# A change to a kernel

A Trainium2 kernel in raw Bass. Each change is traced through the code before it is run; then its result is given, and at the end why.

## The inputs

From the reference program:

~~~python
D_MODEL = 1024
BATCH = 1
SEQ = 512
DEPTH = 4
CHUNK = 64
N_META = 16
N_MIXERS = 3
N_POOL_LAYERS = (DEPTH + 2) // 3
N_DIFF_LAYERS = (DEPTH + 1) // 3
N_CONV_LAYERS = DEPTH // 3
POOL_WINDOWS = (2, 4, 8, 16)
POOL_GROUP = D_MODEL // len(POOL_WINDOWS)
DA_HEADS = 8
DA_HEAD_DIM = D_MODEL // (2 * DA_HEADS)
Q_BLOCK = 128
REL_BUCKETS = 32
REL_MAX_DIST = 128
CONV_WIDTH = 31
FFN_HIDDEN = ((8 * D_MODEL + 3 * 256 - 1) // (3 * 256)) * 256
RMS_EPS = 1e-6
LN_EPS = 1e-5
SUBLN_EPS = 1e-5
kernel_name = 'hybrid_pool_diffattn_conformer_trunk'
_drawn_inputs = setup_inputs
def setup_inputs(seed: int = 0) -> dict:
    key = jax.random.key(seed)
    ks = jax.random.split(key, 32)
    D, F = D_MODEL, FFN_HIDDEN
    return {
        'x': _normal(ks[0], (BATCH, SEQ, D), 1.0),
        'meta_tokens': _normal(ks[1], (N_META, D), 1.0),
        'norm_mix_g': 1.0 + _normal(ks[2], (DEPTH, D), 0.05),
        'norm_ffn_g': 1.0 + _normal(ks[3], (DEPTH, D), 0.05),
        'final_norm_g': 1.0 + _normal(ks[4], (D,), 0.05),
        'rel_bias_table': _normal(ks[5], (REL_BUCKETS, DA_HEADS), 0.5),
        'pool_w': _normal(ks[6], (N_POOL_LAYERS, len(POOL_WINDOWS), POOL_GROUP, POOL_GROUP), POOL_GROUP ** -0.5),
        'pool_b': _normal(ks[7], (N_POOL_LAYERS, D), 0.02),
        'pool_scale': 0.5 + _normal(ks[8], (N_POOL_LAYERS, D), 0.05),
        'attn_w_qkv': _normal(ks[9], (N_DIFF_LAYERS, D, 3 * D), D ** -0.5),
        'attn_w_o': _normal(ks[10], (N_DIFF_LAYERS, D, D), D ** -0.5),
        'attn_lambda_q1': _normal(ks[11], (N_DIFF_LAYERS, DA_HEAD_DIM), 0.1),
        'attn_lambda_k1': _normal(ks[12], (N_DIFF_LAYERS, DA_HEAD_DIM), 0.1),
        'attn_lambda_q2': _normal(ks[13], (N_DIFF_LAYERS, DA_HEAD_DIM), 0.1),
        'attn_lambda_k2': _normal(ks[14], (N_DIFF_LAYERS, DA_HEAD_DIM), 0.1),
        'attn_subln_g': 1.0 + _normal(ks[15], (N_DIFF_LAYERS, 2 * DA_HEAD_DIM), 0.05),
        'conv_w_in': _normal(ks[16], (N_CONV_LAYERS, D, 2 * D), D ** -0.5),
        'conv_b_in': _normal(ks[17], (N_CONV_LAYERS, 2 * D), 0.02),
        'conv_dw_w': _normal(ks[18], (N_CONV_LAYERS, CONV_WIDTH, D), CONV_WIDTH ** -0.5),
        'conv_dw_b': _normal(ks[19], (N_CONV_LAYERS, D), 0.02),
        'conv_ln_g': 1.0 + _normal(ks[20], (N_CONV_LAYERS, D), 0.05),
        'conv_ln_b': _normal(ks[21], (N_CONV_LAYERS, D), 0.02),
        'conv_w_out': _normal(ks[22], (N_CONV_LAYERS, D, D), D ** -0.5),
        'conv_b_out': _normal(ks[23], (N_CONV_LAYERS, D), 0.02),
        'ffn_w_gate': _normal(ks[24], (DEPTH, D, F), D ** -0.5),
        'ffn_w_up': _normal(ks[25], (DEPTH, D, F), D ** -0.5),
        'ffn_w_down': _normal(ks[26], (DEPTH, F, D), F ** -0.5),
    }
def setup_inputs(seed=0):
    import zlib
    import numpy as np
    out = dict(_drawn_inputs(seed))
    spreads = {}
    factors = {'conv_b_in': 6.062, 'conv_dw_b': 3.624, 'conv_ln_b': 6.416, 'conv_b_out': 4.35}
    for name, (base, spread) in spreads.items():
        noise = np.random.default_rng([zlib.crc32(name.encode()), seed]).standard_normal(out[name].shape)
        drawn = base * np.exp(spread * noise) if base else spread * noise
        out[name] = __import__('jax').numpy.asarray(drawn.astype(out[name].dtype))
    for name, factor in factors.items():
        out[name] = (out[name] * factor).astype(out[name].dtype)
    return out
~~~

## The kernel

This version passes the check below. Parts that the changes do not touch are left out, as marked.

~~~python
import math
from contextlib import ExitStack
import numpy as np
import concourse.bass as bass
from concourse import mybir
F32 = mybir.dt.float32
F32R = mybir.dt.float32r
I32 = mybir.dt.int32
ALU = mybir.AluOpType
ACT = mybir.ActivationFunctionType
ds = bass.ds
P = 128
D = 1024
SEQ = 512
META = 16
TOK = META + SEQ
HALF = TOK // 2
NB = D // P
# ... lines 19 to 25 left out
TAPS = 31
TENSOR_TAPS = 13
UPAD = TAPS - 1
WINDOWS = (2, 4, 8, 16)
EDGE = max(WINDOWS)
# ... lines 31 to 38 stand in the diff
FIRST0 = BAND0 + CUT - OVER + WIDE
LOW0 = FIRST0 + CUT
BANDS = LOW0 + EDGE
QT = SEQ // P
RMS_EPS, LN_EPS, SUBLN_EPS = 1e-6, 1e-5, 1e-5
LAM_INIT = 0.8 - 0.6 * math.exp(-0.3 * 1)
SLOT = 1024
# ... lines 46 to 52 left out
SUB = SLOT // 2
# ... lines 54 to 62 left out
(ROW_MIX, ROW_FFN, ROW_POOL_B, ROW_POOL_S, ROW_CONV_IN, ROW_DW, ROW_DWB, ROW_LNG, ROW_LNB,
 ROW_CONV_OUT, ROW_SUBLN) = 0, 4, 8, 10, 12, 14, 45, 46, 47, 48, 49
ROWS = 50
# ... lines 66 to 117 left out
class Memory:
    def __init__(self, nc, ctx):
# ... lines 120 to 122 left out
        ctx.enter_context(nc.sbuf_tensor("arena", [P, words], F32))
# ... lines 124 to 131 left out
        self.ident = new("ident", [P, P])
        self.ones = new("ones", [P, P])
# ... lines 134 to 141 left out
        self.lam_s = new("lam_s", [P, 8])
        self.neg_lam = self.lam_s[:, 4:5]
        self.sub_gain = self.lam_s[:, 5:6]
# ... lines 145 to 152 left out
        self.lam_rows = new("lam_rows", [P, 4, HEAD_DIM])
        self.lam_prod = new("lam_prod", [P, HEAD_DIM])
        self.table = new("table", [HEADS, BUCKETS])
        self.rel = new("rel", [HEADS, REL_PITCH])
        self.vec_rows = new("vec_rows", [ROWS, D])
        self.x_rows = new("x_rows", [P, TILES, D])
# ... lines 159 to 233 left out
        new = Placer(nc, y_at, end)
        self.out_rows = new("out_rows", [P, QT, D])
# ... lines 236 to 242 stand in the diff
        self.rel_once_out = sem("rel_once_out")
        self.rel_out = sem("rel_out")
# ... lines 245 to 247 left out
        self.vec_zeroed = sem("vec_zeroed")
        self.vec_ready = sem("vec_ready")
# ... lines 250 to 255 stand in the diff
        self.lo_ready = sem("lo_ready")
        self.tile_used = sem("tile_used")
        self.h_ready = sem("h_ready")
# ... lines 259 to 292 left out
        self.turned = sem("turned")
# ... lines 294 to 339 left out
def wait(eng, sem, value):
    if not (isinstance(value, int) and value <= 0):
        eng.wait_ge(sem, value)
# ... lines 343 to 363 left out
def trunk(nc, a, out):
    cols, first = plan()
    tiles = len(cols)
    ctx = ExitStack()
# ... lines 368 to 373 stand in the diff
        bands_dram = nc.dram_tensor("bands_scratch", [P, 4, BANDS], F32, kind="Internal").ap()
        rel_dram = nc.dram_tensor("rel_scratch", [HEADS, P, REL_PITCH], F32, kind="Internal").ap()
        def vec_col(row, block):
            return m.vec[:, ds(block * ROWS + row, 1)]
        def blk(t, d, t0=0, n=TOK):
            return t[:, ds(d * TOK + t0, n)]
# ... lines 380 to 386 left out
        def raw_of(kind, c0, c1):
            at = 2 * SLOT * (kind == "up")
            return raw_flat[:, at + c0 * SUB:at + c1 * SUB]
        def x_blocks(low, hw):
            t = m.x_low if low else m.x_high
# ... lines 392 to 401 left out
            return 16 * (first[f"part{layer}"] // 4 + 1 + min(q // 2, MID_PARTS) + pair_of(layer, q) + 1)
        def matrix_of(layer, q, kind):
            return 2 * pair_of(layer, q) + (kind == "up")
# ... lines 405 to 415 stand in the diff
                              (ROW_LNB, "conv_ln_b"), (ROW_CONV_OUT, "conv_b_out")):
                n = a[name].shape[0]
# ... lines 418 to 424 stand in the diff
                sp.dma_start(m.w_raw[:, slot, at_col:at_col + width].rearrange("p (k c) -> p k c", k=src.shape[1]),
                             src).then_inc(raw_in[slot], 16)
            def free(off, i, per):
                if off >= SLOTS:
                    sp.wait_ge(s.lo_ready, off + i * per - SLOTS + 1)
# ... lines 430 to 435 left out
            def load_pairs(name, w0, w1, n):
                t0 = first[name]
                with sp.Fori(0, n // 2) as i:
# ... lines 439 to 441 left out
            def load_out(name, w, split, per_round):
                t0 = first[name]
                per = per_round * len(split)
                with sp.Fori(0, NB // per_round) as i:
# ... lines 446 to 450 left out
            def load_ffn(layer):
                wg, wu, wd = (a[name][layer] for name in ("ffn_w_gate", "ffn_w_up", "ffn_w_down"))
                part0, down0 = first[f"part{layer}"], first[f"down{layer}"]
                def load_product_pair(i, q):
                    f0 = HEAD_F + 2 * q
                    for slot, (w, f) in enumerate(((wg, f0 + 1), (wg, f0), (wu, f0 + 1), (wu, f0))):
                        if q in (0, 2 * MID_PARTS):
                            sp.wait_ge(s.lo_ready, i * 4 + (part0 + 2 * q + slot + 1))
                        else:
                            sp.wait_ge(s.op_lo, i * 12 + 3 * (2 * pair_of(layer, q) - 1 + slot // 2))
                        load(slot, 0, 4, columns(w, 0, D, i * (4 * P) + f * P), 0, SLOT)
                def load_part(i, j):
                    for c in range(4):
                        if j == 0:
                            free(part0 + c, 0, 4)
                        else:
                            sp.wait_ge(s.op_lo, i * 12 + 3 * (2 * pair_of(layer, 2 * j) - 1 + c // 2))
# ... lines 468 to 471 left out
                with sp.Fori(0, MID_PARTS) as i:
# ... lines 473 to 477 left out
                for d in range(NB):
                    if d < 4:
                        sp.wait_ge(s.op_lo, 3 * (2 * pair_of(layer, FFN_PAIRS) - 1 + d // 2))
# ... lines 481 to 483 left out
            load_pool("pool0", 0)
            for n, name in enumerate(("attn_lambda_q1", "attn_lambda_k1", "attn_lambda_q2", "attn_lambda_k2")):
                sp.dma_start(m.lam_rows[:, n, :], a[name].to_broadcast([P, HEAD_DIM])).then_inc(s.lam_in, 16)
            with nc.allow_non_contiguous_dma(reason="256 values, once"):
                sp.dma_start(m.table[:, :], a["rel_bias_table"].rearrange("b h -> h b")).then_inc(s.table_in, 16)
# ... lines 489 to 503 left out
            sp.wait_ge(s.tile_used, tiles)
            sp.dma_start(m.gain_rows[:, :], a["final_norm_g"].rearrange("(o n) -> o n", o=1).to_broadcast([P, D]))\
                .then_inc(s.gain_in, 16)
            for i in range(QT):
                sp.wait_ge(s.out_ready, i + 1)
                sp.dma_start(out[0, i * P:(i + 1) * P, :], m.out_rows[:, i, :]).then_inc(s.out_done, 16)
            sp.wait_ge(s.out_done, 16 * QT)
        @block.gpsimd
        def _(pool):
            pool.memset(m.vec_rows[:, :], 0.0).then_inc(s.vec_zeroed, 1)
# ... lines 514 to 545 left out
            def sum_squares(r, hn):
                wait(pool, s.token_sums, r)
                wait(pool, s.rstd_sums, spreads(r))
                if r not in SUMS_OF_SQUARES:
                    pool.wait_ge(s.h_ready, NB * hn + 1)
                pool.memset(m.sumsq[:, :], 0.0)
                pool.drain()
                with pool.Fori(0, NB) as d:
# ... lines 554 to 556 left out
                    else:
                        pool.wait_ge(s.h_ready, d + (NB * hn + 1))
# ... lines 559 to 561 left out
                    pool.tensor_tensor(m.sumsq[:, :], m.sumsq[:, :], square, ALU.add).then_inc(s.sumsq_ready, 1)
# ... lines 563 to 609 left out
            with pool.Fori(0, NB - 1) as d:
                pool.wait_ge(s.cv_ready, d + 1)
                pool.tensor_tensor(m.cv_sum[:, :], m.cv_sum[:, :], blk(m.cv, d), ALU.add).then_inc(s.cv_summed, 1)
# ... lines 613 to 621 left out
        def _(pe):
# ... lines 623 to 631 left out
            def sum_tokens(r, starts=(0, 128, 256, 384, TOK - P), bank=7):
                pe.wait_ge(s.sumsq_ready, NB * (pool_sums(r) + 1))
                for n, t in enumerate(starts):
                    if t + P > TOK:
                        pe.matmul(ps[:, bank, n:n + 1], m.sumsq[:, TOK - P:TOK], m.ones[:, 0:1], start=True, stop=True)
                    rows = min(P, TOK - t)
                    mm = pe.matmul(ps[0:rows, bank, n:n + 1], m.sumsq[:, t:t + rows], m.ones[:, 0:1], start=True,
                                   stop=True)
                mm.then_inc(s.token_sums, 1)
            def sum_squares(r, square, between=None):
                nth = SUMS_OF_PAIRS.index(r)
                for j in range(PAIRS):
# ... lines 644 to 646 left out
                    for n, t in enumerate((0, 128, 256, 384, TOK - P)):
                        mm = pe.matmul(ps[:, 7, n * PAIRS + j:n * PAIRS + j + 1], blk(square, 2 * j, t, P),
                                       m.ones[:, 0:1], start=True, stop=True)
                mm.then_inc(s.token_sums, 1)
            def spread_rstd(r):
                pe.wait_ge(s.diag_ready, spreads(r) + 1)
                for hf in range(2):
                    mm = pe.matmul(ps[:, 6 + hf, 0:HALF], m.ones[:, :], m.square[:, hf * HALF:(hf + 1) * HALF],
                                   start=True, stop=True)
                mm.then_inc(s.rstd_sums, 1)
            def pool_layer(name, which, r, yn, hn):
                t0 = first[name]
                def rows_times_weights(i):
                    base = 2 * (i % 4)
                    rows = TILE_ROWS[i]
                    if i == 3 and r not in SUMS_OF_ROWS:
                        pe.wait_ge(s.rstd_ready, r + 1)
                    if i == 4:
                        pe.wait_ge(s.z_ready, TILES * which + 1)
                    for g in range(4):
# ... lines 667 to 670 left out
                        for k in range(2):
                            at = (2 * g + k) * TOK + TILE_STARTS[i]
                            for n, (y, w) in enumerate(((m.y_hi, m.w_hi), (m.y_lo, m.w_hi), (m.y_hi, m.w_lo))):
                                mm = pe.matmul(out, y[:, at:at + rows], w[:, (t0 + g) % SLOTS, k * 256:(k + 1) * 256],
                                               start=k == 0 and n == 0, stop=k == 1 and n == 2)
                        if i == TILES - 1:
                            mm.then_inc(s.tile_used, 1)
                    if i < TILES - 1:
                        mm.then_inc(s.z_done, 1)
                pe.wait_ge(s.h_ready, NB * hn)
                if r in SUMS_OF_ROWS:
                    for i in range(TILES):
                        rows_times_weights(i)
                    pe.wait_ge(s.band_ready, 1)
                else:
                    rows_times_weights(0)
                    rows_times_weights(1)
                    sum_tokens(r, TILE_STARTS)
                    for i in range(2, TILES):
                        rows_times_weights(i)
                    pe.wait_ge(s.bands_in, 16)
            def windows(d, which, hn):
                g, base = d // 2, 4 + 2 * (d % 2)
                low, high = ps[:, base, CUT:512], ps[:, base + 1, 0:WIDE]
                def z_of(i):
                    if d == 0 and i in (0, TILES - 1):
                        pe.wait_ge(s.z_ready, TILES * which + max(i + 1, TILES - 1))
                    return [t[0:TILE_ROWS[i], i, d * P:(d + 1) * P] for t in (m.z_hi, m.z_lo)]
                if d >= 2:
                    pe.wait_ge(s.h_ready, NB * hn + d - 1)
                hi, lo = z_of(0)
# ... lines 702 to 708 stand in the diff
                        mm = pe.matmul(out[:, c0:c1], z, m.bands[0:TILE_ROWS[i], g, at:at + c1 - c0],
                                       start=i == 2 and n == 0, stop=i in (1, 4) and n == 1)
                mm.then_inc(s.pooled, 1)
            def convolve(c, par):
                pe.wait_ge(s.taps_ready, c + 1)
                pe.wait_ge(s.u_lo_ready, c + 1)
                for tap in range(TENSOR_TAPS):
                    for n, (w, u) in enumerate(((m.tap_hi, m.u_hi), (m.tap_hi, m.u_lo), (m.tap_lo, m.u_hi))):
# ... lines 717 to 721 left out
            def pair_layer(name, n, e0, r, yn, hn, t0, half, conv=False, pooled=None):
                tile0 = first[name]
                def head_by_blocks():
                    if pooled is None:
                        pe.wait_ge(s.h_ready, NB * hn + 4)
# ... lines 727 to 740 left out
                def pairs(i, head, pars=range(2)):
                    for par in pars:
# ... lines 743 to 745 left out
                        elif head:
                            pe.wait_ge(s.h_ready, NB * hn + 7 + par)
                        else:
                            pe.wait_ge(s.pairs_read, i * 2 + (e0 + par - 1))
                        for c in range(2):
# ... lines 751 to 764 left out
                            if head and par == 0:
                                if c == 0:
                                    pe.wait_ge(s.h_ready, NB * (hn + 1))
# ... lines 768 to 781 left out
            def out_layer(name, hn, x_hi, x_lo, split, per_round, ready, ready0, entry, t0=0, half=HALF):
                tile0 = first[name]
                per = per_round * len(split)
                def round_of(i, head):
                    for g in range(per_round):
# ... lines 787 to 789 left out
                        else:
                            pe.wait_ge(s.h_ready, i * per_round + (NB * hn + g - 1))
# ... lines 792 to 805 left out
            def conv_out():
# ... lines 807 to 819 left out
                for g in range(NB):
                    if g >= 4:
                        pe.wait_ge(s.lo_ready, tile0 + g + 1)
                        pe.wait_ge(s.h_ready, NB * H_CONV + g - 3)
                    for k in range(NB - 2 if g < 4 else 0, NB):
                        part(g, k)
            def ffn(layer, r, yn, hn, t0=0, half=HALF, pooled=None):
# ... lines 827 to 832 left out
                def products(i, q, kind):
# ... lines 834 to 837 left out
                    def product(sub, t, bank):
                        for k in range(4):
                            at = sub * SUB + k * P
# ... lines 841 to 899 left out
                def down():
# ... lines 901 to 916 left out
                    for d in range(2, NB):
                        pe.wait_ge(s.lo_ready, down0 + d + 1)
                        if d >= 4:
                            pe.wait_ge(s.h_ready, NB * (hn + 1) + d - 3)
# ... lines 921 to 933 left out
            def project(h, par, c, k0, k1):
                head = isinstance(h, int) and h == 0
                tile0 = first["attn"]
                if k0 == 0:
                    if head and c == 0:
                        pe.wait_ge(s.h_ready, NB * H_FFN0 + 7)
# ... lines 940 to 954 left out
            def score(h, par, j):
                wait(pe, s.scores_read, h * 5 + j)
# ... lines 957 to 987 left out
            def o_sums(h):
# ... lines 989 to 992 left out
                mm.then_inc(s.turned, 1)
            def spread_factors(h):
                pe.wait_ge(s.o_diagonal, h + 1)
                pe.matmul(ps[:, 7, 0:QT * P], m.ones[:, :], m.o_diag[:, 0:QT * P], start=True, stop=True)
                pe.matmul(ps[:, 6, 0:META], m.ones[0:META, :], m.o_diag[0:META, QT * P:TOK], start=True, stop=True)\
                    .then_inc(s.turned, 1)
            def turn_rows(rows, meta):
                for i, tile in enumerate(rows):
                    pe.transpose(ps[:, 7, i * P:(i + 1) * P], tile, m.ident[:, :])
                pe.transpose(ps[:, 6, 0:P], meta, m.ident[:, :]).then_inc(s.turned, 1)
            def banks67_free(h, what):
                wait(pe, s.turned_lo, turn_number(h, what))
            def attn_out(g, k):
                tile = first["attn_out"] + g
                if k == 0:
# ... lines 1008 to 1016 left out
                    elif g >= 4:
                        pe.wait_ge(s.h_ready, NB * H_ATTN + g - 3)
# ... lines 1019 to 1023 left out
            def turn_last_weights(h):
# ... lines 1025 to 1027 left out
                pe.transpose(ps[:, 6, P:2 * P], m.weights_meta[:, :], m.ident[:, :]).then_inc(s.turned, 1)
            def attention_step(h, par, proj, mid, old):
# ... lines 1030 to 1044 left out
                if proj and isinstance(h, int) and h == 0:
                    pe.wait_ge(s.h_ready, NB * (H_FFN0 + 1))
# ... lines 1047 to 1071 left out
                if mid:
                    banks67_free(h, "w01")
                    turn_weights(h1, (0, 1)).then_inc(s.turned, 1)
# ... lines 1075 to 1086 left out
                if mid:
                    banks67_free(h, "w2")
                    turn_weights(h1, (2,)).then_inc(s.turned, 1)
            def attention_end():
# ... lines 1091 to 1105 left out
                for g in range(3):
                    attn_out(g, HEADS - 1)
                for g in range(3, NB):
# ... lines 1109 to 1128 stand in the diff
            attention_step(0, 0, True, False, False)
            attention_step(1, 1, True, True, False)
            with pe.Fori(1, HEADS // 2) as i:
# ... lines 1132 to 1137 left out
            def fill(n):
                for _ in range(n):
                    pe.matmul(ps[:, 0, 0:HALF], m.y_hi[:, 0:P], m.y_hi[:, 0:HALF], start=True, stop=True)
            pe.wait_ge(s.cv_summed, NB - 1)
            for hf in range(2):
                pe.matmul(ps[:, 4 + hf, 0:HALF], m.ones[:, :], m.cv_sum[:, hf * HALF:(hf + 1) * HALF],
# ... lines 1144 to 1146 left out
            for hf in range(2):
                mm = pe.matmul(ps[:, 4 + hf, 0:HALF], m.ones[:, :], blk(m.cv, NB - 1, hf * HALF, HALF),
# ... lines 1149 to 1159 left out
            pe.wait_ge(s.h_ready, NB * (H_FFN3 + 1))
            for i in range(QT):
                if i == 3:
                    pe.wait_ge(s.rstd_ready, R_FINAL + 1)
                for d in range(NB):
                    col = d * TOK + META + i * P
                    mm = pe.transpose(ps[:, 2 * i + d // 4, (d % 4) * P:(d % 4 + 1) * P], m.h[:, col:col + P],
                                      m.ident[:, :])
# ... lines 1168 to 1179 left out
        def _(act):
# ... lines 1181 to 1188 left out
            def y_hi(d, hn, yn, row, t0, n):
                act.wait_ge(s.h_ready, d + (NB * hn + 1))
                act.activation(blk(m.y_hi, d, t0, n), blk(m.h, d, t0, n), ACT.Copy, scale=vec_col(row, d))\
                   .then_inc(s.y_hi_ready, 1)
            def squares(ready, ready0, src, square):
                for d in range(NB):
                    act.wait_ge(ready, ready0 + d + 1)
                    act.activation(blk(square, d), blk(src, d), ACT.Square).then_inc(s.square_ready, 1)
# ... lines 1197 to 1211 left out
            def pool_layer(name, which, r, y_in, hn, yn, row):
# ... lines 1213 to 1215 left out
                if name == "pool0":
                    act.wait_ge(s.vec_ready, 1)
                    for d in range(NB):
                        y_hi(d, H_IN, Y_POOL0, ROW_MIX + 0, 0, TOK)
                    act.wait_ge(s.band_built, 1)
                    act.activation(m.bands[:, :, 0:LOW0], m.bands_raw[:, :, :], ACT.Copy).then_inc(s.band_hi_ready, 1)
# ... lines 1222 to 1228 stand in the diff
                if name == "pool0":
                    act.wait_ge(s.band_ready, 1)
                    act.dma_start(bands_dram, m.bands[:, :, :].bitcast(F32)).then_inc(s.bands_out, 16)
                act.wait_ge(s.tok_ready, which + 1)
                for i in range(TILES):
                    if i < TILES - 1:
                        act.wait_ge(s.z_done, (TILES - 1) * which + i + 1)
                    else:
                        act.wait_ge(s.tile_used, tile0 + 4)
# ... lines 1238 to 1243 stand in the diff
                    y_hi(d, hn, yn, row, 0, TOK)
                    act.activation(blk(m.x_square, d), blk(m.h, d), ACT.Square).then_inc(s.square_ready, 1)
                if name == "pool0":
                    act.wait_ge(s.rel_ready, 1)
                    act.dma_start(rel_once, m.rel[:, :]).then_inc(s.rel_once_out, 16)
            def ffn(layer, hn, yn, row, t0=0, n=TOK):
# ... lines 1250 to 1253 left out
                def pair(f):
# ... lines 1255 to 1261 left out
                    act.activation(blk(m.hid_hi, f, t0, n), m.hid[:, 0:n], ACT.Copy).then_inc(s.hid_hi_ready, 1)
# ... lines 1263 to 1349 left out
            def weights_hi(h, what, j0, j1):
                act.wait_ge(s.turned, turn_number(h, what) + 1)
# ... lines 1352 to 1360 left out
            def copy_rows(h):
                act.wait_ge(s.pv_done, h + 1)
                wait(act, s.o_lo_ready, h)
                wait(act, s.o_guessed, h)
# ... lines 1365 to 1368 left out
            def o_hi(h):
                act.wait_ge(s.o_normed, h + 1)
                act.activation(blk(m.o_hi, h), m.o_raw[:, :], ACT.Copy).then_inc(s.o_hi_ready, 1)
            def attention_step(h, proj, mid, old):
# ... lines 1373 to 1386 left out
                if mid:
                    act.wait_ge(s.turned, turn_number(h, "v") + 1)
# ... lines 1389 to 1406 left out
                if proj:
                    wait(act, s.scores_done, h * 5)
                    for c, (hi, x) in enumerate(((m.q_hi, m.q), (m.k_hi, m.k))):
                        act.wait_ge(s.qkv_read, h * 3 + (c + 1))
                        act.activation(hi[:, :], x[:, :], ACT.Copy).then_inc(s.qk_hi_ready, 1)
                if mid:
                    weights_hi(h, "w2", 2, 2)
                    exponentials(h1, 4)
# ... lines 1415 to 1422 stand in the diff
            for t in range(2):
                split_hi(t, 0, 0, cols[t])
            pool_layer("pool0", 0, R_POOL0, Y_POOL0, H_POOL0, Y_FFN0, ROW_FFN + 0)
            act.wait_ge(s.lam_sums, 1)
            act.activation(m.lam_s[:, 2:4], m.lam_s[:, 0:2], ACT.Exp).then_inc(s.lam_exps, 1)
# ... lines 1428 to 1441 left out
            def conv_gate(c):
                par = conv_parity[0] % 2
                conv_parity[0] += 1
                wait(act, s.conv_done, c - 1)
                for tap in range(TENSOR_TAPS):
                    for dst, w in ((m.tap_hi, m.vec_hi), (m.tap_lo, m.vec_lo)):
                        e = act.activation(dst[:, par, tap, :], m.ident[:, :], ACT.Copy,
                                           scale=w[:, ds(c * ROWS + (ROW_DW + tap), 1)].bitcast(F32))
                e.then_inc(s.taps_ready, 1)
                act.wait_ge(s.pairs_read, c + (2 * HEAD_F + 1))
                act.activation(m.cv_sig[:, :], m.cv_gate[:, :], ACT.Sigmoid, bias=vec_col(ROW_CONV_IN + 1, c))\
# ... lines 1453 to 1463 left out
            for c in range(NB):
                act.wait_ge(s.cv_scaled, c + 1)
                act.activation(blk(m.cv, c), blk(m.cv, c), ACT.Silu, scale=vec_col(ROW_LNG, c),
                               bias=vec_col(ROW_LNB, c)).then_inc(s.cv_silu_ready, 1)
                act.wait_ge(s.cv_silu_ready, c + 1)
                act.activation(blk(m.cv_hi, c), blk(m.cv, c), ACT.Copy).then_inc(s.cv_hi_ready, 1)
            def conv_out(d):
                y_hi(d, H_CONV, Y_FFN2, ROW_FFN + 2, 0, TOK)
                act.activation(blk(m.cv_square, d), blk(m.h, d), ACT.Square).then_inc(s.square_ready, 1)
# ... lines 1473 to 1477 left out
        def _(dve):
# ... lines 1479 to 1504 left out
            def add_squares(r, j, square):
                dve.wait_ge(s.square_ready, squares_before(r) + 2 * j + 2)
                a, b = blk(square, 2 * j), blk(square, 2 * j + 1)
                dve.tensor_tensor(a, a, b, ALU.add).then_inc(s.square_pairs, 1)
            def rstd_of(r, eps, n=5, spread=True):
                dve.wait_ge(s.token_sums, r + 1)
                sums = m.tok_x[:, 0:n] if r in SUMS_OF_ROWS else ps[:, 7, 0:n]
                if r in SUMS_OF_PAIRS:
                    sums = m.tok_x[:, 0:n]
                    dve.tensor_reduce(out=sums, in_=ps[:, 7, 0:n * PAIRS].rearrange("p (n j) -> p n j", j=PAIRS),
                                      axis=mybir.AxisListType.X, op=ALU.add)
                    dve.drain()
                e = dve.tensor_scalar(m.tok_x[:, 0:n], sums, 1.0 / D, eps, ALU.mult, ALU.add)
# ... lines 1518 to 1523 left out
                for i in range(QT):
                    dve.tensor_scalar(m.square[:, i * P:(i + 1) * P], m.ident[:, :], m.tok_r[:, i:i + 1], None,
                                      ALU.mult)
                dve.tensor_scalar(m.square[:, QT * P:TOK], m.ident[:, P - META:P], m.tok_r[:, QT:QT + 1], None,
# ... lines 1528 to 1554 left out
            def pool_layer(name, which, r, yn, hn, row):
                tile0 = first[name]
                def add_windows(d):
# ... lines 1558 to 1560 left out
                    means = ps[:, base:base + 2, :].rearrange("p b n -> p (b n)")[:, CUT:CUT + TOK]
                    dve.scalar_tensor_tensor(out=blk(m.h, d), in0=means, scalar=vec_col(ROW_POOL_S + which, d),
                                             in1=blk(m.h, d), op0=ALU.mult, op1=ALU.add).then_inc(s.h_ready, 1)
                for c in (2, 3):
                    split_lo(tile0 + c, 0, 0, cols[tile0 + c])
                if name == "pool0":
                    for d in range(NB):
                        y_lo(d, Y_POOL0, ROW_MIX + 0, 0, TOK)
                    dve.wait_ge(s.band_hi_ready, 1)
                    dve.tensor_tensor(m.bands[:, :, LOW0:BANDS], m.bands_raw[:, :, FIRST0:FIRST0 + EDGE],
# ... lines 1571 to 1576 stand in the diff
                    two = [t[0:n, i, :].rearrange("p (b n) -> p b n", b=2) for t in (m.z_lo, m.z_hi)]
                    dve.scalar_tensor_tensor(out=two[0], in0=ps[0:n, base:base + 2, :], scalar=m.tok_r[0:n, i:i + 1],
                                             in1=two[1].bitcast(F32), op0=ALU.mult, op1=ALU.subtract)\
# ... lines 1580 to 1587 left out
            def out_rounds(name, per_group, n_rounds, half, t0, bank_bias, yn, row, sets=(0, 4), early=0):
                def add(d):
# ... lines 1590 to 1593 left out
                    hd = halves(blk(m.h, d, t0, SEQ if half == SEQ else 2 * half), half)
                    if bank_bias is None:
                        e = dve.tensor_tensor(hd, banks(base, half), hd, ALU.add)
                    else:
                        e = dve.scalar_tensor_tensor(out=hd, in0=banks(base, half), scalar=vec_col(bank_bias, d),
                                                     in1=hd, op0=ALU.add, op1=ALU.add)
                    e.then_inc(s.h_ready, 1)
                def low(d):
# ... lines 1602 to 1604 left out
                rounds(name, NB, per_group, n_rounds, low, None, early, add)
            def ffn(layer, r, yn, row, t0=0, half=HALF):
# ... lines 1607 to 1611 left out
                def scaled_rows():
                    for d in range(NB):
                        e = dve.scalar_tensor_tensor(out=blk(m.x_low if d < 4 else m.x_high, d % 4, 0, n), in0=blk(m.h, d, t0, n),
                                                     scalar=vec_col(ROW_FFN + layer, d), in1=m.rstd[:, t0:t0 + n],
                                                     op0=ALU.mult, op1=ALU.mult)
                    e.then_inc(s.x_made, 1)
                def factor_lo(nth, first_t, n_t, src):
                    dve.wait_ge(s.t_hi_ready, 4 * layer + nth)
                    at = (slice(None), slice(first_t, first_t + n_t) if n_t > 1 else first_t, slice(None), slice(0, hw))
                    dve.tensor_tensor(m.t_lo[at], src, m.t_hi[at].bitcast(F32), ALU.subtract).then_inc(s.t_ready, 1)
                def factors_first():
                    low, high = x_blocks(True, hw), x_blocks(False, hw)
                    dve.wait_ge(s.x_made, 2 * layer + 1)
                    dve.tensor_tensor(low[:, 1], low[:, 1], low[:, 0], ALU.subtract)
                    factor_lo(1, B11, 1, low[:, 0])
                    factor_lo(2, B21, 2, high)
                def factors_second():
                    low, high = x_blocks(True, hw), x_blocks(False, hw)
                    dve.drain()
                    dve.tensor_tensor(high[:, 1], high[:, 1], low[:, 1], ALU.subtract)
                    dve.drain()
                    dve.tensor_tensor(high[:, 0], high[:, 0], high[:, 1], ALU.subtract)
                    dve.tensor_tensor(low[:, 0], high[:, 1], low[:, 0], ALU.subtract).then_inc(s.x_made, 1)
# ... lines 1635 to 1657 left out
                def operands_lo(i, q, kind, step):
                    mat = matrix_of(layer, q, kind)
                    c0, c1, sub = ((1, 4, 0), (2, 4, 3), (0, 2, 5))[step - 1]
                    hi, lo = ring[kind]
                    at = slice(sub * SUB, (sub + c1 - c0) * SUB)
# ... lines 1663 to 1677 left out
                def add_c11(i, q, kind):
                    dst, at = (m.gate4, 0) if kind == "gate" else (m.up4, HALF)
# ... lines 1680 to 1683 left out
                    dve.tensor_tensor(dst[:, 0:2, 0:hw], ps[:, 2:4, 0:hw], s1, ALU.add).then_inc(s.c11_ready, 1)
                def add_c22(i, q, kind):
# ... lines 1686 to 1692 left out
                    dve.tensor_tensor(dst[:, 3, 0:hw], ps[:, 5, 0:hw], two[:, 0], ALU.add).then_inc(s.c22_ready, 1)
                def add_c21(i, q, kind):
                    dst = m.gate4 if kind == "gate" else m.up4
                    dve.wait_ge(s.products, i * 28 + PRODUCTS * (matrix_of(layer, q, kind) + 1))
                    dve.tensor_tensor(dst[:, 1:3, 0:hw], ps[:, 6:8, 0:hw], two, ALU.add).then_inc(s.c21_ready, 1)
# ... lines 1698 to 1730 left out
                def add_part(i, j, c):
# ... lines 1732 to 1738 left out
                    dve.tensor_tensor(hd, src, hd, ALU.add).then_inc(s.part_read, 1)
# ... lines 1740 to 1794 left out
            def combine(h, j):
# ... lines 1796 to 1804 left out
                dve.scalar_tensor_tensor(out=w[0:rows, 0:keys], in0=m.scores[0:rows, 1, 0:keys],
                                         scalar=m.row_ratio[0:rows, 0:1], in1=m.scores[0:rows, 0, 0:keys],
                                         op0=ALU.mult, op1=ALU.add).then_inc(s.weights_ready, 1)
                if j == QT:
                    wait(dve, s.o_guessed, h)
                    dve.scalar_tensor_tensor(out=m.row_eps[:, :], in0=m.row_sum[:, 0:5], scalar=SUBLN_EPS,
                                             in1=m.row_sum[:, 0:5], op0=ALU.mult, op1=ALU.mult)
            def weights_lo(h, what, j0, j1):
# ... lines 1813 to 1815 left out
                at = (slice(None), slice(0, keys), slice(j0 * P, (j1 + 1) * P))
# ... lines 1817 to 1824 left out
            def guess_factors(h, step):
                dve.wait_ge(s.turned, turn_number(step, "sums") + 1)
                dve.scalar_tensor_tensor(out=m.o_x[:, :], in0=ps[:, 6, 0:QT + 1], scalar=1.0 / P,
                                         in1=m.row_eps[:, :], op0=ALU.mult, op1=ALU.add).then_inc(s.turned_lo, 1)
# ... lines 1829 to 1833 left out
            def norm_rows(h, step):
                dve.wait_ge(s.turned, turn_number(step, "o") + 1)
# ... lines 1836 to 1845 left out
            def read_projection(h, par, c, x, scale):
                dve.wait_ge(s.tile_used, h * 4 + (first["attn"] + (1, 2, 4)[c]))
                dve.scalar_tensor_tensor(out=halves(x[:, :]), in0=banks(proj_banks(par, c), HALF), scalar=scale,
                                         in1=halves(m.rstd[:, :]), op0=ALU.mult, op1=ALU.mult)\
                   .then_inc(s.qkv_read, 1)
            def attention_step(h, par, proj, mid, old):
# ... lines 1852 to 1898 left out
                if proj:
                    read_projection(h, par, 2, m.v, 1.0)
                    for c, (lo, hi, x) in enumerate(((m.q_lo, m.q_hi, m.q), (m.k_lo, m.k_hi, m.k))):
# ... lines 1902 to 1906 left out
                    combine(h1, 4)
                if proj:
                    split_lo(t0 + 5, h, 4, SLOT)
# ... lines 1910 to 1935 stand in the diff
                                     in1=m.lam_s[:, 2:3], op0=ALU.add, op1=ALU.subtract)
            ffn(0, R_FFN0, Y_ATTN, ROW_MIX + 1)
            attention_step(0, 0, True, False, False)
# ... lines 1939 to 1952 left out
            def add_products(c, par):
                dve.wait_ge(s.conv_done, c + 1)
                dve.tensor_tensor(halves(blk(m.cv, c)), banks(4 * par + 2, HALF), halves(blk(m.cv, c)), ALU.add)\
                   .then_inc(s.cv_ready, 1)
            def conv_block(c):
# ... lines 1958 to 1967 left out
                dve.scalar_tensor_tensor(out=m.cv_u[:, UPAD:], in0=m.cv_a[:, :], scalar=vec_col(ROW_CONV_IN, c),
                                         in1=m.cv_sig[:, :], op0=ALU.add, op1=ALU.mult).then_inc(s.u_ready, 1)
                dve.drain()
                sums = (blk(m.cv, c), m.cv_odd[:, :])
                for n, tap in enumerate(range(TENSOR_TAPS, TAPS)):
                    u = m.cv_u[:, tap:tap + TOK]
                    if n == 0:
                        dve.tensor_scalar(sums[0], u, vec_col(ROW_DW + tap, c), vec_col(ROW_DWB, c), ALU.mult, ALU.add)
                    elif n == 1:
                        dve.tensor_scalar(sums[1], u, vec_col(ROW_DW + tap, c), None, ALU.mult)
                    else:
                        if n % 2 == 0:
                            dve.drain()
                        dve.scalar_tensor_tensor(out=sums[n % 2], in0=u, scalar=vec_col(ROW_DW + tap, c),
                                                 in1=sums[n % 2], op0=ALU.mult, op1=ALU.add)
# ... lines 1983 to 1989 left out
                dve.tensor_tensor(sums[0], sums[0], sums[1], ALU.add)
# ... lines 1991 to 2012 left out
            for c in range(NB):
                dve.tensor_tensor(blk(m.cv, c), blk(m.cv, c), m.rstd[:, :], ALU.mult).then_inc(s.cv_scaled, 1)
# ... lines 2015 to 2046 left out
~~~

## The check

Each version is built for the chip and then run in the instruction-level simulator with its race detector on. The run must end, and the outputs must be finite and agree with the reference within bounds. A version can fail by a data race, a semaphore race, a deadlock, NaN or inf, wrong values, a read of memory that it has not written, or a refusal by the build. The simulator fills memory that was never written with NaN and refuses most reads of bytes that still belong to an earlier tile.

## Change 1, to the kernel above

~~~diff
--- before.py
+++ after.py
@@ -31,8 +31,9 @@
 CUT = 2 * P
 OVER = CUT - EDGE + 1
 TILES = 5
-TILE_STARTS = (0, P, OVER, OVER + P, OVER + 2 * P)
-TILE_ROWS = (P, P, P, P, TOK - OVER - 2 * P)
+LAST = 32
+TILE_STARTS = (0, P, OVER, OVER + P, TOK - LAST)
+TILE_ROWS = (P, P, P, TOK - LAST - OVER - P, LAST)
 WIDE = TOK - CUT
 BAND0 = TILE_STARTS[-1] - CUT
 BAND_N = P + EDGE
@@ -236,7 +237,6 @@
         self.gain_rows = new("gain_rows", [P, D])
 class Semaphores:
     def __init__(self, sem):
-        self.x_in = sem("x_in")
         self.vec_in = sem("vec_in")
         self.lam_in = sem("lam_in")
         self.table_in = sem("table_in")
@@ -250,6 +250,7 @@
         self.consts_ready = sem("consts_ready")
         self.rel_ready = sem("rel_ready")
         self.rows_turned = sem("rows_turned")
+        self.turned_read = sem("turned_read")
         self.lam_sums = sem("lam_sums")
         self.lam_exps = sem("lam_exps")
         self.hi_ready = sem("hi_ready")
@@ -368,6 +369,7 @@
     with ctx:
         m = Memory(nc, ctx)
         s = Semaphores(lambda name: ctx.enter_context(nc.semaphore(name)))
+        x_in = [ctx.enter_context(nc.semaphore(f"x_in{i}")) for i in range(TILES)]
         raw_in = [ctx.enter_context(nc.semaphore(f"raw_in{i}")) for i in range(SLOTS)]
         ps = ctx.enter_context(nc.psum_tensor("ps", [P, 8, 512], F32))
         rel_once = nc.dram_tensor("rel_once", [HEADS, REL_PITCH], F32, kind="Internal").ap()
@@ -405,11 +407,11 @@
         block = ctx.enter_context(nc.Block())
         @block.sync
         def _(sp):
-            sp.dma_start(m.x_rows[0:META, 0, :], a["meta_tokens"]).then_inc(s.x_in, 16)
-            sp.dma_start(m.x_rows[META:P, 0, :], a["x"][0, 0:P - META, :]).then_inc(s.x_in, 16)
+            sp.dma_start(m.x_rows[0:META, 0, :], a["meta_tokens"]).then_inc(x_in[0], 16)
+            sp.dma_start(m.x_rows[META:P, 0, :], a["x"][0, 0:P - META, :]).then_inc(x_in[0], 16)
             for i in range(1, TILES):
-                t, n = TILE_STARTS[i] - META, TILE_ROWS[i]
-                sp.dma_start(m.x_rows[0:n, i, :], a["x"][0, t:t + n, :]).then_inc(s.x_in, 16)
+                t, n = TILE_STARTS[i] - META, LAST if i == TILES - 1 else P
+                sp.dma_start(m.x_rows[0:n, i, :], a["x"][0, t:t + n, :]).then_inc(x_in[i], 16)
             sp.wait_ge(s.vec_zeroed, 1)
             for row, name in ((ROW_MIX, "norm_mix_g"), (ROW_FFN, "norm_ffn_g"), (ROW_POOL_B, "pool_b"),
                               (ROW_POOL_S, "pool_scale"), (ROW_DWB, "conv_dw_b"), (ROW_LNG, "conv_ln_g"),
@@ -418,7 +420,8 @@
                 sp.dma_start(m.vec_rows[row:row + n, :], a[name]).then_inc(s.vec_in, 16)
             sp.dma_start(m.vec_rows[ROW_CONV_IN:ROW_CONV_IN + 2, :],
                          a["conv_b_in"].rearrange("o (r n) -> (o r) n", r=2)).then_inc(s.vec_in, 16)
-            sp.dma_start(m.vec_rows[ROW_DW:ROW_DW + TAPS, :], a["conv_dw_w"][0]).then_inc(s.vec_in, 16)
+            for t, n in ((0, 16), (16, TAPS - 16)):
+                sp.dma_start(m.vec_rows[ROW_DW + t:ROW_DW + t + n, :], a["conv_dw_w"][0, t:t + n, :]).then_inc(s.vec_in, 16)
             sp.dma_start(m.vec_rows[ROW_SUBLN:ROW_SUBLN + 1, 0:P], a["attn_subln_g"]).then_inc(s.vec_in, 16)
             def load(off, i, per, src, at_col, width):
                 slot = off % SLOTS
@@ -702,7 +705,7 @@
                 pe.matmul(low, hi, m.bands[:, g, FIRST0:FIRST0 + CUT], start=True, stop=False)
                 pe.matmul(low, lo, m.bands[:, g, FIRST0:FIRST0 + CUT], start=False, stop=False)
                 pe.matmul(low[:, 0:EDGE], hi, m.bands[:, g, LOW0:BANDS], start=False, stop=False)
-                for i, out, c0, c1 in ((1, low, 0, CUT), (2, high, 0, WIDE), (3, high, 0, WIDE), (4, high, 0, WIDE)):
+                for i, out, c0, c1 in ((1, low, P, CUT), (2, high, 0, WIDE), (3, high, OVER + P - CUT - 1, CUT), (4, high, WIDE - LAST, WIDE)):
                     hi, lo = z_of(i)
                     at = BAND0 + c0 + (CUT if i > 1 else 0) - TILE_STARTS[i]
                     for n, z in enumerate((hi, lo)):
@@ -1109,20 +1112,23 @@
                     for k in range(HEADS):
                         attn_out(g, k)
             pe.wait_ge(s.consts_ready, 1)
-            pe.wait_ge(s.x_in, 16 * (TILES + 1))
-            for d in range(NB):
-                wait(pe, s.h_ready, d - 2)
-                for i, t in enumerate(TILE_STARTS):
-                    n = OVER - P if i == 1 else TILE_ROWS[i]
-                    at = 512 - OVER + t if t < OVER else t - OVER
-                    mm = pe.transpose(ps[:, 2 * (d % 3) + (t >= OVER), at:at + n], m.x_rows[0:n, i, d * P:(d + 1) * P],
-                                      m.ident[0:n, 0:n])
+            for _ in range(10):
+                pe.matmul(ps[:, 6, 0:P], m.ones[:, :], m.ones[:, :], start=True, stop=True)
+            for i, n in enumerate(TILE_ROWS):
+                pe.wait_ge(x_in[i], 32 if i == 0 else 16)
+                if i >= 3:
+                    pe.wait_ge(s.turned_read, i - 2)
+                for d in range(NB):
+                    mm = pe.transpose(ps[:, 2 * (i % 3) + d // 4, (d % 4) * P:(d % 4) * P + n],
+                                      m.x_rows[0:n, i, d * P:(d + 1) * P], m.ident[0:n, 0:n])
                 mm.then_inc(s.rows_turned, 1)
-            pe.wait_ge(s.vec_in, 16 * 11)
+            pe.wait_ge(s.vec_in, 16 * 12)
             for d in range(NB):
                 mm = pe.transpose(ps[:, 7, d * ROWS:(d + 1) * ROWS], m.vec_rows[:, d * P:(d + 1) * P],
                                   m.ident[0:ROWS, 0:ROWS])
             mm.then_inc(s.rows_turned, 1)
+            for _ in range(14):
+                pe.matmul(ps[:, 6, 0:P], m.ones[:, :], m.ones[:, :], start=True, stop=True)
             pe.wait_ge(s.vec_ready, 1)
             pool_layer("pool0", 0, R_POOL0, Y_POOL0, H_POOL0)
             ffn(0, R_FFN0, Y_FFN0, H_POOL0, pooled=0)
@@ -1222,7 +1228,7 @@
                 else:
                     act.wait_ge(s.token_sums, r + 1)
                 act.wait_ge(s.vec_bias_ready, 1)
-                for d in range(NB):
+                def add_bias(d):
                     act.wait_ge(s.y_ready, NB * y_in + d + 1)
                     act.activation(blk(m.h, d), blk(m.h, d), ACT.Identity, bias=m.pool_bs[:, which, d:d + 1])\
                        .then_inc(s.h_biased, 1)
@@ -1238,6 +1244,9 @@
                     base, n = 2 * (i % 4), TILE_ROWS[i]
                     act.activation(m.z_hi[0:n, i, :].rearrange("p (b n) -> p b n", b=2), ps[0:n, base:base + 2, :],
                                    ACT.Copy, scale=m.tok_r[0:n, i:i + 1]).then_inc(s.z_hi_ready, 1)
+                    if i < TILES - 1:
+                        add_bias(2 * i)
+                        add_bias(2 * i + 1)
                 for c in (4, 5):
                     split_hi(tile0 + c, 0, 0, cols[tile0 + c])
                 for d in range(NB):
@@ -1415,8 +1424,8 @@
                 if old and not mid:
                     o_hi(h2)
             act.wait_ge(s.tok_cleared, 1)
-            act.wait_ge(s.x_in, 16 * (TILES + 1))
             for i, n in enumerate(TILE_ROWS):
+                act.wait_ge(x_in[i], 32 if i == 0 else 16)
                 e = act.activation(m.row_squares[0:n, i, :], m.x_rows[0:n, i, :], ACT.Square,
                                    accum_out=m.tok_x[0:n, i:i + 1])
             e.then_inc(s.token_sums, 1)
@@ -1571,6 +1580,15 @@
                                       m.bands[:, :, FIRST0:FIRST0 + EDGE].bitcast(F32), ALU.subtract)\
                        .then_inc(s.band_ready, 1)
                 rstd_of(r, RMS_EPS, TILES, False)
+                if name == "pool0":
+                    dve.wait_ge(s.lam_in, 16 * 4)
+                    for n in range(2):
+                        dve.drain()
+                        e = dve.tensor_tensor_reduce(out=m.lam_prod[:, :], in0=m.lam_rows[:, 2 * n, :],
+                                                     in1=m.lam_rows[:, 2 * n + 1, :], scale=1.0, scalar=0.0, op0=ALU.mult,
+                                                     op1=ALU.add, accum_out=m.lam_s[:, n:n + 1])
+                    e.then_inc(s.lam_sums, 1)
+                    dve.tensor_scalar(m.sub_gain[:, :], vec_col(ROW_SUBLN, 0), 1.0 - LAM_INIT, None, ALU.mult)
                 for i in range(TILES):
                     base, n = 2 * (i % 4), TILE_ROWS[i]
                     dve.wait_ge(s.z_hi_ready, TILES * which + i + 1)
@@ -1910,26 +1928,23 @@
                 if old and not mid:
                     norm_rows(h2, h)
                     o_lo(h2)
-            for d in range(NB):
-                dve.wait_ge(s.rows_turned, d + 1)
-                turned = ps[:, 2 * (d % 3):2 * (d % 3) + 2, :].rearrange("p b n -> p (b n)")[:, 512 - OVER:512 - OVER + TOK]
-                dve.tensor_copy(blk(m.h, d), turned).then_inc(s.h_ready, 1)
+            for i, n in enumerate(TILE_ROWS):
+                dve.wait_ge(s.rows_turned, i + 1)
+                at = TILE_STARTS[i]
+                for b in range(2):
+                    e = dve.tensor_copy(m.h[:, 4 * b * TOK:4 * (b + 1) * TOK].rearrange("p (d t) -> p d t", d=4)[:, :, at:at + n],
+                                        ps[:, 2 * (i % 3) + b, :].rearrange("p (d t) -> p d t", d=4)[:, :, 0:n])
+                if i < TILES - 1:
+                    e.then_inc(s.turned_read, 1)
+            e.then_inc(s.h_ready, NB)
             for t in range(2):
                 split_lo(t, 0, 0, cols[t])
-            dve.wait_ge(s.rows_turned, NB + 1)
+            dve.wait_ge(s.rows_turned, TILES + 1)
             dve.tensor_copy(m.vec[:, :], ps[:, 7, 0:NB * ROWS]).then_inc(s.vec_ready, 1)
             dve.drain()
             by_block = m.vec[:, :].rearrange("p (d r) -> p r d", d=NB)
             dve.tensor_tensor(m.pool_bs[:, :, :], by_block[:, ROW_POOL_B:ROW_POOL_B + 2, :],
                               by_block[:, ROW_POOL_S:ROW_POOL_S + 2, :], ALU.mult).then_inc(s.vec_bias_ready, 1)
-            dve.wait_ge(s.lam_in, 16 * 4)
-            for n in range(2):
-                dve.drain()
-                e = dve.tensor_tensor_reduce(out=m.lam_prod[:, :], in0=m.lam_rows[:, 2 * n, :],
-                                             in1=m.lam_rows[:, 2 * n + 1, :], scale=1.0, scalar=0.0, op0=ALU.mult,
-                                             op1=ALU.add, accum_out=m.lam_s[:, n:n + 1])
-            e.then_inc(s.lam_sums, 1)
-            dve.tensor_scalar(m.sub_gain[:, :], vec_col(ROW_SUBLN, 0), 1.0 - LAM_INIT, None, ALU.mult)
             pool_layer("pool0", 0, R_POOL0, Y_FFN0, H_POOL0, ROW_FFN + 0)
             dve.wait_ge(s.lam_exps, 1)
             dve.scalar_tensor_tensor(out=m.neg_lam[:, :], in0=m.lam_s[:, 3:4], scalar=-LAM_INIT,
~~~

### Trace

1. The diff, hunk by hunk.
 - Constants: `TILE_STARTS` becomes (0,128,241,369,496), `TILE_ROWS` (128,128,128,127,32). `BAND0` and all that hangs on it move.
 - Semaphores: `x_in` becomes five; `turned_read` is new.
 - SP: x loads per tile; `conv_dw_w` in two DMAs.
 - PE `windows`: column ranges of tiles 1, 3 and 4 narrowed.
 - PE start: transposes by tile into banks 0 to 5; warm-up matmuls in bank 6; `vec_in` 16*12.
 - ACT: bias adds move inside the tile loop; per-tile `x_in` waits.
 - DVE: copies to `m.h` by tile, `h_ready` raised by 8 once; the lambda block moves into `pool_layer`.

2. Tile arithmetic. OVER = 256-16+1 = 241 and TOK = 528. Row 3 is 528-32-241-128 = 127, so tile 3 holds tokens 369..495 and tile 4 holds 496..527. SP loads tile 3 with t = 353, n = 128 (x rows 353..480, within 512), and tile 4 with t = 480, n = 32, ending at 512. The 128th row of tile 3 is loaded and not used. `m.tok_x[0:127, 3]` leaves row 127 at what `tok_cleared` left; the clearing line is not printed, but every later use stops at `0:n`.

3. Band columns. BAND0 = 496-256 = 240, WIDE = 272, FIRST0 = 240+256-241+272 = 527, LOW0 = 783, BANDS = 799. A column j for row p means output minus input = j-240-p.
 - i=1: c 128..256, at = 240+128-128 = 240, up to 368.
 - i=2: at = 240+0+256-241 = 255, up to 527, exactly FIRST0.
 - i=3: c0 = 241+128-256-1 = 112 (token 368), at = 240+112+256-369 = 239, up to 383.
 - i=4: c0 = 240, at = 240+240+256-496 = 240, up to 272.
 Is any influence cut off? Tile 1 reaches only 128..255 in `low`. Tile 3 reaches 369..510, and columns 112..256 are tokens 368..511. Tile 4 reaches 496..527. Tile 2 covers all of `high`, and its rows from 241 supply the 15 tokens before 256. No contribution is lost or doubled.

4. Written bits. In `low`, the FIRST0 matmul has start=True over 256 columns. In `high`, i=2, n=0 starts over 272. The narrower matmuls then add where the bit is set. The last `stop=True` no longer covers all columns; the Trainium skill's PSUM page says `last_mm` has no observable effect. Widths 128, 272, 144 and 32 are even; an odd moving offset already occurred (old i=1: 241-128 = 113).

5. Input waits. Tile 0 receives two DMAs, so 32 is its full total; the others receive 16. PE and ACT both wait the full count per tile. The vec list has 8 + conv_in + 2 dw + subln = 12 DMAs, matching 16*12. The rows split 14..29 and 30..44 covers 31 taps.

6. Transpose ring. Tile i uses banks 2*(i%3) and the next: i=0 banks 0,1; 1 banks 2,3; 2 banks 4,5; 3 banks 0,1 after `turned_read` 1; 4 banks 2,3 after `turned_read` 2. Block d lies at (d%4)*128, at most 512 columns. DVE increments `turned_read` on the b=1 copy, four times, so both values arrive. `rows_turned` reaches 5 for tiles and 6 for vec, and DVE waits i+1, then TILES+1. No cycle appears.

7. Copies into `m.h`. For b=0 the destination is blocks 0..3 at `at:at+n`, shape (128,4,n), and the source has the same shape. Tiles 1 and 2 both write tokens 241..255, with equal values, from DVE with no `drain` between. Is that a race? The accesses are two writes by one engine in program order, with another copy between them. The skill's PSUM page gives VectorE a strict FIFO, and its VectorE page says the next op does not start until the pipe empties; its measured hazard is a read after a write. The lambda loop puts a drain between two writes of `lam_prod`, which leaves some doubt over the detector. This stays an open risk, not a shown fault.

8. `e.then_inc(s.h_ready, NB)`. It goes from 0 to 8 once, after the last copy. Readers wait d+1 (`y_hi`, H_IN presumably 0) or NB*hn (PE). PE enters banks 0..3 again only after `h_ready`, hence after tile 3 and 4 reads. A step of 8 on a compute instruction departs from the usual 1; no printed line refuses it.

9. Warm-ups. Both groups write bank 6, each with start=True, after `consts_ready`; whether that semaphore covers `ones` is in left-out lines. DVE reads bank 7 meanwhile, a different bank. Tile 3 of `rows_times_weights` enters banks 6 and 7 after `vec_ready`, which the DVE copy from bank 7 raises.

10. Bias adds. `add_bias(2*i)` and `add_bias(2*i+1)` for i = 0..3 give d = 0..7, eight increments as before. Each waits `y_ready`, raised before DVE reaches the z tiles, so ACT cannot block DVE. The waits on `token_sums` and `vec_bias_ready` still stand ahead of them. `y_hi(d, hn, ...)` after the loop still waits `h_ready`.

11. Lambda block. DVE waits `lam_in` 64. SP reaches those DMAs after `load_pool`, whose four tiles wait for no `lo_ready`. ACT waits `lam_sums` after its `pool_layer`; DVE waits `lam_exps` after its own. `vec_col(ROW_SUBLN, 0)` follows the drain after the vec copy. Could `lam_rows` share bytes with a buffer first written in the tile loop? The placer bases are not printed. `rel`, placed two after `lam_prod`, is still sent out at the end of this layer, which argues against it.

12. `sum_tokens` with the new starts: t = 369 takes rows = 128; t = 496 takes the full-column matmul, then 32 rows. Both stay within `sumsq`.

13. Weighing. No fault is certain on the printed lines. The riskiest new access is the double write of `m.h` tokens 241..255; program order on VectorE and the final `h_ready` increment close it, unless the detector demands a drain for write after write. The forecast is a pass with real doubt, a data race being the next candidate.

Verdict before the run: it passes the check (chance of passing: 60 in 100).

### Result

The version failed with a data race.

~~~text
RaceCondition: Single-core race (core 0)
WRITE(h_49) without proper synchronization with prior op WRITE(h_49) which is DVE instruction #3, but this WRITE is only synchronized with DVE instructions through #0.
Prior Instruction I-15016 : DVE TensorCopy wait:S[rows_turned]>=2 out=[dt.float32@h_49_set+128:[[4224, 128], [528, 4], [1, 128]]] in=[dt.float32@ps_set+1024:[[4096, 128], [1, 512]]] 
Current Instruction I-15019 : DVE TensorCopy wait:S[rows_turned]>=3 out=[dt.float32@h_49_set+241:[[4224, 128], [528, 4], [1, 128]]] in=[dt.float32@ps_set+2048:[[4096, 128], [1, 512]]] 
~~~

## Trying a fix

Step 7 names the pair: tile 1's copy (prior, +128, 128 columns) and tile 2's (current, +241) share tokens 241..255, without the ordering between the writes that the detector requires. Tile 2 already supplies those tokens, so tile 1 should copy only OVER - P = 113 columns; no other tiles overlap.

~~~diff
--- before.py
+++ after.py
@@ -1932,4 +1932,5 @@
                 dve.wait_ge(s.rows_turned, i + 1)
                 at = TILE_STARTS[i]
+                n = OVER - P if i == 1 else n
                 for b in range(2):
                     e = dve.tensor_copy(m.h[:, 4 * b * TOK:4 * (b + 1) * TOK].rearrange("p (d t) -> p d t", d=4)[:, :, at:at + n],
~~~

The copies now cover 0..127, 128..240, 241..368, 369..495 and 496..527, so every token of `m.h` is written once and no two writes meet. Semaphore counts and PSUM banks stay the same. What remains is a second fault hidden by the first: the moved lambda block may share bytes with a buffer written in the tile loop, and the placer lines are left out. A pass is more likely than not. Chance of passing: 75 in 100.

The patched version passed the check.

The run confirms that the race came from tokens 241..255 being written twice, and it reports nothing behind it; the patched version was not run on a chip. The patch cures the fault by cutting those tokens out of tile 1's copy, the earlier of the two writes, so it adds no ordering. The change's tiling stays whole. The PE still transposes all 128 rows of tile 1, 15 of which are now unread; starting tile 2's copy at token 256 would serve as well.

## Why change 1 failed

The rule comes from the message: two DVE writes of the same bytes need a synchronization, and program order does not count. Before the change, `n = OVER - P if i == 1 else TILE_ROWS[i]` cut tile 1 in the transpose, and one copy per block covered all tokens once.

The chip would not be harmed by this pair: both tiles load the same x rows for those tokens, so either order leaves equal values.

The trace in hindsight. Step 7 found the exact pair of writes and asked "Is that a race?", then left it "an open risk, not a shown fault". It assumed that VectorE's FIFO and pipe drain order two writes for the check. It also quoted half of the VectorE page, which adds that a next op that is not held starts earlier.

The printed code pointed the other way: `dve.drain()` stands between the two writes of `lam_prod`, and the removed cut of tile 1 to `OVER - P` had kept tokens 241..255 from being delivered twice. Step 7 saw the first and did not use the second. Step 6 traced the waits but did not ask whether `rows_turned` 3 carries the completion of tile 1's copy; it does not, because the PE awaits `turned_read` only under `if i >= 3`.

Step 13 then leaned on "program order on VectorE and the final `h_ready` increment". That increment follows both copies and can order only later accesses, not the two copies between themselves. Step 13 did name a data race as the next candidate.

Step 2 also has a false reason, though it did not cause this failure: not every later use of `m.tok_x` stops at `0:n` rows. `rstd_of` writes `m.tok_x[:, 0:n]`, where `n` counts columns, so it takes all 128 partitions and includes row 127 of column 3.

To carry over. When a copy is re-split along tiles that overlap, compute each destination range; where two overlap on VectorE, look for a drain or a wait that carries the first write's completion, since this checker does not accept program order, even for equal values.
